# A change to a kernel

A Trainium2 kernel in Tile. Each change is traced through the code before it is run; then its result is given, and at the end why.

## The inputs

From the reference program:

~~~python
D_MODEL = 1024
BATCH = 1
SEQ = 512
DEPTH = 2
N_EVEN = (DEPTH + 1) // 2
N_ODD = DEPTH // 2
EPS = 1e-6
NEG_INF = -1e30
Q_BLOCK = 128
FOX_WIDTH = D_MODEL // 2
FOX_HEAD_DIM = 64
FOX_HEADS = FOX_WIDTH // FOX_HEAD_DIM
SC_WIDTH = D_MODEL - FOX_WIDTH
SC_GROUPS = SC_WIDTH // 64
SC_K = 3
AB_IN = 3 * FOX_WIDTH + FOX_HEADS + 3 * SC_WIDTH
LRU_WIDTH = D_MODEL
LRU_BW = 256
LRU_BLOCKS = LRU_WIDTH // LRU_BW
RG_CONV_K = 4
RG_C = 8.0
RG_MIN_RAD = 0.9
RG_MAX_RAD = 0.999
MEM_LEN = 256
MEM_HEADS = 4
MEM_HEAD_DIM = D_MODEL // MEM_HEADS
D_FF = ((8 * D_MODEL // 3 + 255) // 256) * 256
D_MIX = D_MODEL
POOL_WIDTH = D_MIX // 4
POOL_WINDOWS = (2, 4, 8, 16)
POOL_GROUP_DIM = POOL_WIDTH // len(POOL_WINDOWS)
NSA_WIDTH = D_MIX - POOL_WIDTH
N_Q_HEADS = 8
HEAD_DIM = NSA_WIDTH // N_Q_HEADS
N_KV_GROUPS = 2
HEADS_PER_GROUP = N_Q_HEADS // N_KV_GROUPS
KV_WIDTH = N_KV_GROUPS * HEAD_DIM
N_BRANCHES = 3
CMP_STRIDE = 16
CMP_BLOCK = 2 * CMP_STRIDE
SLC_BLOCK = 64
WINDOW = 512
def setup_inputs(seed=0):
    out = dict(first_inputs(seed))
    for name, value in second_inputs(seed + 1).items():
        if name != "x":
            out[name + "_2"] = value
    return out
def setup_inputs(seed=0):
    import zlib
    import numpy as np
    out = dict(_drawn_inputs(seed))
    spreads = {}
    factors = {'g_mix_post': 2.668,
     'g_cross_pre': 3.039,
     'g_cross_post': 2.722,
     'g_ffn_pre': 2.776,
     'g_ffn_post': 3.911,
     'c_conv_b': 3.164,
     'c_b_a': 39.359,
     'c_b_i': 8.0,
     'pool_scale_2': 22.623,
     'cmp_pos_k_2': 90.331,
     'cmp_k_w1_2': 2.841,
     'cmp_k_w2_2': 2.874,
     'cmp_pos_v_2': 33.072,
     'ln1_b_2': 3.445,
     'b_gate_2': 2.855}
    for name, (base, spread) in spreads.items():
        noise = np.random.default_rng([zlib.crc32(name.encode()), seed]).standard_normal(out[name].shape)
        drawn = base * np.exp(spread * noise) if base else spread * noise
        out[name] = jnp.asarray(drawn.astype(out[name].dtype))
    for name, factor in factors.items():
        out[name] = (out[name] * factor).astype(out[name].dtype)
    return out
~~~

## The kernel

This version passes the check below. Parts that the changes do not touch are left out, as marked.

~~~python
from contextlib import ExitStack
import numpy as np
import concourse.bass as bass
import concourse.tile as tile
from concourse import mybir
from concourse._compat import with_exitstack
F32 = mybir.dt.float32
F32R = mybir.dt.float32r
AF = mybir.ActivationFunctionType
OP = mybir.AluOpType
AX = mybir.AxisListType
P = 128
T = 512
NT = T // P
D = 1024
ND = D // P
DEPTH = 2
MEM = 256
# ... lines 19 to 24 left out
FOXW = 512
HD2 = 96
# ... lines 27 to 29 left out
AHEAD = 4
LOADS = 2
WBUFS = AHEAD + 4
# ... lines 33 to 39 stand in the diff
def _taps(w):
    w = np.asarray(w)
    return w.reshape(w.shape[0], -1, P).transpose(2, 0, 1).reshape(P, -1)
# ... lines 43 to 46 left out
def _params():
# ... lines 48 to 55 left out
        ent.append(((n,), ND, lambda i, n=n: _cols(i[n][0])))
# ... lines 57 to 78 left out
    at, o = {}, 0
    for key, n, _ in ent:
        at[key] = (o, n)
        o += n
    return ent, at, o
def _kt(name, idx, rows, c0, cn):
# ... lines 85 to 90 stand in the diff
def _pack(order, inp):
    out = np.zeros((len(order), P, UNIT), np.float32)
    for u, key in enumerate(order):
        for name, idx, r, rn, c, cn, to_r, to_c in key:
            out[u, to_r:to_r + rn, to_c:to_c + cn] = inp[name][idx][r:r + rn, c:c + cn]
# ... lines 96 to 98 left out
        self.nc, self.pool, self.src, self.order, self.record = nc, pool, src, order, record
        self.loaded, self.split, self.used = 0, 0, 0
        self.stage, self.parts, self.high, self.held = {}, {}, [], set()
        self.behind = lambda: None
# ... lines 103 to 119 left out
            h = pool.tile([P, UNIT], F32R, tag="wh", bufs=WBUFS, name=f"wh{i}")
            l = pool.tile([P, UNIT], F32R, tag="wl", bufs=WBUFS, name=f"wl{i}")
# ... lines 122 to 129 left out
    def boost(self, n=1):
        if not self.record:
            self._low(self.split - 1)
            self._ahead(self.split + n + LOADS, self.split + n)
# ... lines 134 to 136 left out
    def take(self, key, hold=False, ahead=AHEAD):
        i = self.used
        if hold:
            self.held.add(i)
        if self.record:
            self.order.append(key)
            self._ahead(i + 1, i + 1)
        else:
            assert self.order[i] == key, (i, key, self.order[i])
            self._low(i + ahead - 1)
            self._ahead(i + 1 + ahead + LOADS, i + 1 + ahead)
        self._low(i)
        self.used += 1
        self.behind()
        h, l = self.parts.pop(i)
        return (h, l, i) if hold else (h, l)
    def release(self, units):
        self.held -= {u[2] for u in units}
def _run_all(gen):
    try:
        while True:
            next(gen)
    except StopIteration as e:
        return e.value
def _weave(main, fill, rate):
    due = 0.0
    for _ in main:
        due += rate
        while due >= 1.0:
            due -= 1.0
            next(fill, None)
    for _ in fill:
        pass
# ... lines 170 to 174 left out
    def add(self, gen):
        if next(gen, self) is not self:
            self.live.append(gen)
# ... lines 178 to 180 left out
class _Group:
    def __init__(self, core, keysets, rhs, rows, parts):
        self.c, self.rhs, self.rows, self.parts, self.n = core, rhs, rows, parts, len(keysets)
        self.keys = list(zip(*keysets))
        self.at = [(i, j) for i, keys in enumerate(self.keys) for j in range(_width(keys[0]) // P)]
        self.units, self.pss = {}, None
    def step(self, part, k):
        c = self.c
        self.pss = self.pss or [c.ps() for _ in range(self.n)]
        i, j = self.at[k]
        several = len(self.parts) > 1
        if part == 0 and j == 0:
            self.units[i] = [c.W.take(key, True, 0 if several else AHEAD) for key in self.keys[i]]
        (t0, t1), r = self.parts[part], self.rows[k]
        b = [x[:, t0:t1] for x in self.rhs(k)]
        w = slice(P * j, P * j + P)
        for ps, u in zip(self.pss, self.units[i]):
            c.mm3(ps[:, t0:t1], (u[0][:r, w], u[1][:r, w]), b, k == 0, k == len(self.rows) - 1)
        if part == len(self.parts) - 1 and self.at[k + 1:k + 2] != [(i, j + 1)]:
            c.W.release(self.units.pop(i))
# ... lines 201 to 207 stand in the diff
            self.group = _Group(self.c, [self.keys(m) for m in range(self.grouped)], self.rhs, self.rows, ((0, T),))
        self.group.step(0, self.done)
        self.done += 1
    def early(self, chunks, there):
        c, behind = self.c, [None, None]
        for k in chunks + [None, None]:
            while k is not None and not there(k):
                yield "out"
            yield "out"
            last, ready = behind
            if last is not None:
                c.lo(c.hl[:, last], c.y[:, last], c.hh[:, last])
            if k is not None:
                c.hi(c.hh[:, k], c.y[:, k])
            if ready is not None:
                yield "unit"
                self.step()
            behind = [k, last]
    def full(self):
        if self.grouped:
# ... lines 228 to 239 stand in the diff
                at = [(u, slice(P * j, P * j + P)) for u, key in zip(units, self.keys(m)) for j in range(_width(key) // P)]
                for k in range(K):
                    (wh, wl, _), w = at[k]
                    r = self.rows[k]
                    c.mm3(ps[:, t0:t1], (wh[:r, w], wl[:r, w]), [x[:, t0:t1] for x in self.rhs(k)], k == 0, k == K - 1)
# ... lines 245 to 250 left out
    def add(self, m, src, t0, t1):
        c, act = self.c, self.c.nc.scalar.activation
        if self.parts is None:
            self.parts = [c.t("acc", 2), c.t("sq", 2)]
        if m in (0, ND - 1):
            act(self.parts[m > 0][:, t0:t1], src, AF.Square)
            return
        acc, sq = self.parts[0][:, t0:t1], c.t()[:, t0:t1]
        act(sq, src, AF.Square)
        c.nc.gpsimd.tensor_tensor(acc, acc, sq, op=OP.add)
# ... lines 261 to 264 left out
    def tile(self, m, ps, t0, t1):
        c, nc = self.c, self.c.nc
        y, src = c.y[:, m, t0:t1], ps[:, t0:t1]
        if self.summed:
            nc.vector.scalar_tensor_tensor(y, src, 0.5, y, op0=OP.mult, op1=OP.add)
            self.y2.add(m, y, t0, t1)
        else:
            self.y2.add(m, src, t0, t1)
            nc.scalar.activation(y, src, AF.Copy)
    def sums(self, half):
        self.ps = self.c.ps()
# ... lines 276 to 299 left out
        x, hh, hl = c.x[:, k, t0:t1], c.hh[:, k, t0:t1], c.hl[:, k, t0:t1]
# ... lines 301 to 306 left out
class _LayerNorm:
    def __init__(self, core, g, b, scale=None, out=None):
        self.c, self.g, self.b, self.scale, self.out = core, g, b, scale, out
# ... lines 310 to 312 left out
        x, src = c.x[:, m, t0:t1], ps[:, t0:t1]
# ... lines 314 to 320 left out
            mean = c.ps("Y")
# ... lines 322 to 335 left out
        ps = self.ps = c.ps()
# ... lines 337 to 339 left out
        c, nc, ps = self.c, self.c.nc, self.ps
# ... lines 341 to 350 left out
    def steps(self):
        c, nc = self.c, self.c.nc
        rest = None
        for half, (t0, t1) in enumerate(HALVES):
            R, C = self.RC[half][:, :HALF], self.RC[half][:, HALF:]
# ... lines 356 to 377 left out
class _Core:
    def __init__(self, ctx, tc, w, pv, ramp, xT, memT, out, order, record):
# ... lines 380 to 382 left out
        _, at, npv = _params()
        const = ctx.enter_context(tc.tile_pool(name="const", bufs=1))
        main = ctx.enter_context(tc.tile_pool(name="main", bufs=1))
# ... lines 386 to 390 left out
        self.hh = main.tile([P, ND, T], F32R, name="hh")
        self.hl = main.tile([P, ND, T], F32R, name="hl")
        self.y = main.tile([P, ND, T], F32, name="y")
        pvt = const.tile([P, npv], F32, name="pvt")
        self.pv = lambda *key: pvt[:, at[key][0]:at[key][0] + at[key][1]]
        self.memT, self.ramp = memT, ramp
        xv = xT.rearrange("(c p) t -> p c t", p=P)
        self.W = _Weights(nc, wpool, w, order, record)
        self.bg = _Stages()
        self.W.behind = self.bg.tick
# ... lines 401 to 411 left out
        self.ident = self.pv("ident")
# ... lines 413 to 419 left out
    def t(self, tag="t", bufs=5, w=T, dt=F32):
        return self.tmp.tile([P, w], dt, tag=tag, bufs=bufs, name=tag)
    def s(self, w=8):
        return self.tmp.tile([P, 8], F32, tag="s", bufs=24, name="s")[:, :w]
    def ps(self, tag="ps"):
        return self.psum.tile([P, T], F32, tag=tag, bufs=6 if tag == "ps" else 2, name=tag)
    def lo(self, out, src, hi):
        self.nc.vector.tensor_tensor(out, src, hi.bitcast(F32), op=OP.subtract)
    def hi(self, out, src, scale=1.0):
        self.nc.scalar.activation(out, src, AF.Copy, scale=scale)
    def split(self, h, l, src):
        self.hi(h, src)
        self.lo(l, src, h)
    def cut(self, k):
        self.W.boost()
        self.split(self.hh[:, k], self.hl[:, k], self.y[:, k])
    def mm3(self, ps, a, b, start, stop):
        (ah, al), (bh, bl) = a, b
        mm = self.nc.tensor.matmul
        mm(ps, ah, bh, start=start, stop=False)
        mm(ps, ah, bl, start=False, stop=False)
        mm(ps, al, bh, start=False, stop=stop)
    def h(self, k, rows=P, c0=0, c1=T):
        return self.hh[:rows, k, c0:c1], self.hl[:rows, k, c0:c1]
    def lin(self, keys, rhs, rows, M=P, N=T, tag="ps"):
        ps = None
        k, K = 0, len(rows)
        for key in keys:
            yield "unit"
            ps = ps or self.ps(tag)
            wh, wl = self.W.take(key)
            for j in range(_width(key) // P):
                r = rows[k]
                c = slice(P * j, P * j + M)
                self.mm3(ps[:M, :N], (wh[:r, c], wl[:r, c]), rhs(k), k == 0, k == K - 1)
                k += 1
# ... lines 456 to 461 stand in the diff
        self.nc.vector.tensor_tensor(d.rearrange("p (n q) -> p n q", q=P), self.ident[:, None, :].to_broadcast(shape),
                                     col[:, :, None].to_broadcast(shape), op=OP.mult)
        return d
    def spread(self, d):
        ps = self.ps("Y")[:, :d.shape[-1]]
        self.nc.tensor.matmul(ps, self.ones, d, start=True, stop=True)
# ... lines 468 to 470 left out
    def compact(self, ps, accs, n, j0=0):
# ... lines 472 to 481 left out
        ps = self.ps("Y")
# ... lines 483 to 489 left out
        ps = _run_all(products)
        return ps, r, self.spread(d)
    def keep(self, ps, w=T, tag="R", bufs=2):
        r = self.t(tag, bufs)
        self.nc.scalar.activation(r[:, :w], ps[:, :w], AF.Copy)
        return r
    def prenorm(self, g):
        sums = _Squares(self)
        for c in range(ND):
            x = self.x[:, c]
            self.hi(self.hh[:, c], x, g[:, c:c + 1])
            self.nc.vector.scalar_tensor_tensor(self.hl[:, c], x, g[:, c:c + 1], self.hh[:, c].bitcast(F32),
                                                op0=OP.mult, op1=OP.subtract)
            sums.add(c, x, 0, T)
        return sums.parts
    def join(self, products, post, first, hooks={}):
        for m, ps in products.full():
            if m in hooks:
# ... lines 508 to 514 stand in the diff
        def advance(n):
            nonlocal done
            while done < n:
                next(steps)
# ... lines 519 to 534 stand in the diff
            post.spread(1)
# ... lines 536 to 555 stand in the diff
        nc = self.nc
        def hidden(pg, pu, hh, hl, R):
            th, a, b = self.t(), self.t(), self.t()
            g = pg
            if R is not None:
# ... lines 561 to 572 left out
        R = None
        with self.tc.tile_pool(name="ffn", bufs=1) as pool:
# ... lines 575 to 606 left out
TURN, SCORES, VALUES, FILL = 0, 1, 2, 3
HIGH, EXP = 0, 1
MAX, FACTOR, LOW, AFTER = 0, 1, 2, 3
class _Fill:
    def __init__(self, gen):
        self.gen, self.due = gen, 0.0
        self.kind = next(gen, None)
    def step(self):
        self.kind = next(self.gen, None)
    def units(self):
        while self.due >= 1.0 and self.kind == "unit":
            self.due -= 1.0
            self.step()
    def finish(self):
        while self.kind:
            self.step()
def _pipe(jobs, ready=lambda n: None, fills=()):
    live, n = [], 0
    jobs = list(jobs)
    while n < len(jobs) or live:
        work = []
        for fill, due in fills:
# ... lines 629 to 641 left out
        for _, f in sorted(work, key=lambda w: w[0]):
            f()
        n += 1
# ... lines 645 to 651 stand in the diff
        def start():
# ... lines 653 to 658 stand in the diff
            nc.scalar.activation(p, box["s"][:, :n], AF.Exp, bias=m, accum_out=z)
        def factor():
            p = box["p"]
            nc.vector.reciprocal(r, z)
            if gate is not None:
# ... lines 664 to 672 left out
                turned[:] = [self.pool.tile([P, w], F32R, tag=f"pt{x}", name=f"pt{x}") for x in "hl"]
# ... lines 674 to 683 left out
        for _ in range(self.probs - 4):
# ... lines 685 to 691 left out
    def keys(self, turned, k, q0):
        o = self.stride * k
        return [pt[:, o + q0:o + T] for pt in turned]
# ... lines 695 to 706 left out
def fox(c, state):
    nc = c.nc
    name = "ab_w_in"
    with c.tc.tile_pool(name="fox", bufs=1) as pool:
        vh = pool.tile([P, NT, FOXW], F32R, name="vh")
        vl = pool.tile([P, NT, FOXW], F32R, name="vl")
        kz = [[[pool.tile([P, T], F32R, name=f"kz{i}{a}{x}") for x in "hl"] for a in "ab"] for i in range(2)]
# ... lines 714 to 719 left out
        pv = [c.ps() for _ in range(NT)]
        pf = c.ps()
        f0 = 3 * FOXW
        rows = [P] * ND
# ... lines 724 to 737 left out
            ps = c.ps("Y")
# ... lines 739 to 755 left out
            ps = c.ps("Y")
# ... lines 757 to 767 left out
        ps, r, R = c.factor(state, c.lin(c.lin_keys(name, 0, 0), c.h, rows))
        R = c.keep(R)
        Rs = c.t("R", 2)
        nc.scalar.activation(Rs, R, AF.Copy, scale=64 ** -0.5)
# ... lines 772 to 777 left out
        def project(p, ps=None):
# ... lines 779 to 783 left out
            q[p] = [pool.tile([P, T], F32R, tag=f"q{x}", bufs=2, name=f"q{x}") for x in "hl"]
# ... lines 785 to 817 left out
        def filling():
            for p in range(1, 4):
                yield from project(p)
# ... lines 821 to 827 stand in the diff
        at = _Attention(c, pool, 384, NT, 4)
        mv, pt, box = {}, {}, {}
        def moving(h):
            mv[h] = pool.tile([P, T], F32R, tag="mv", bufs=2, name="mv")
            nc.gpsimd.tensor_scalar(mv[h], nmov, c.pv("hm8")[:, h:h + 1], 1.0, op0=OP.mult, op1=OP.mult)
        def job(h, i):
            p, a = divmod(h, 2)
            n = (i + 1) * P
            turned = pt.setdefault(h, [])
            def scores():
                S = c.ps()
                w = slice(i * P, n)
                kh, kl = kz[p % 2][a]
                c.mm3(S[:, :n], (q[p][0][:, w], q[p][1][:, w]), (kh[:, :n], kl[:, :n]), True, False)
                nc.tensor.matmul(S[:, :n], stat[:, w], mv[h][:, :n], start=False, stop=False)
                nc.tensor.matmul(S[:, w], c.identr, c.causal, start=False, stop=True)
                return S
            def values():
                ps = box[h] = c.ps("Y")
# ... lines 847 to 849 left out
            def take():
                half = slice(64 * a, 64 * a + 64)
                nc.scalar.activation(c.y[half, p], box.pop(h)[half], AF.Copy)
                if a == 1:
                    taken.add(p)
            return at.tile(scores, i, n, turned, None, (values, take) if i == NT - 1 else None)
        fill = _Fill(filling())
        jobs = []
# ... lines 858 to 874 left out
        self.h = [pool.tile([P, ND, MEM], F32R, name=f"mem{x}") for x in "hl"]
        src = c.memT.rearrange("(c p) t -> p c t", p=P)
# ... lines 877 to 901 left out
        self.k, self.v, self.raw = {}, {}, {}
# ... lines 903 to 915 left out
        self.raw[h] = [pk]
        pv = []
        for k0 in range(0, ND, 2):
# ... lines 919 to 930 left out
        pk, ts = self.raw[h][0], []
        self.k[h] = [self.pool.tile([P, 2, MEM], F32R, tag=f"k{x}", bufs=2, name=f"k{x}") for x in "hl"]
# ... lines 933 to 942 left out
        pv = self.raw.pop(h)[1]
        self.v[h] = [self.pool.tile([P, 2, MEM], F32R, tag=f"v{x}", bufs=2, name=f"v{x}") for x in "hl"]
# ... lines 945 to 951 left out
def cross(c, l, mem, first, state, pool):
    nc = c.nc
    rows = [P] * ND
# ... lines 955 to 958 left out
            q[h] = [pool.tile([P, 2, T], F32R, tag=f"q{x}", bufs=2, name=f"q{x}") for x in "hl"]
        qh, ql = (x[:, m] for x in q[h])
        t = c.t()
        nc.vector.tensor_tensor(t, ps, Rs, op=OP.mult)
# ... lines 963 to 973 left out
    _, _, R = c.factor(state, between(fill))
    Rs = c.t("R", 2)
    nc.scalar.activation(Rs, R, AF.Copy, scale=1.0 / 16)
    for j, ps in enumerate(first):
        c.bg.add(keep_q(j // 2, j % 2, ps, nc.gpsimd))
        next(fill)
        if j == 1:
# ... lines 981 to 987 stand in the diff
            yield from mem.project(h)
            yield "out"
            c.bg.add(mem.take_k(h))
            c.bg.add(mem.take_v(h))
            done["h"] = h + 1
            if h < 3:
                pss = []
                for m in range(2):
                    pss.append((yield from c.lin(qk(2 * (h + 1) + m), c.h, rows)))
                yield "out"
                for m, ps in enumerate(pss):
                    c.bg.add(keep_q(h + 1, m, ps, nc.vector))
        yield from products.early([0, 1, 2, 3, 4, 5], taken.__contains__)
    at = _Attention(c, pool, T, 2)
    pt, box, taken = {}, {}, set()
    def job(h, i):
        turned = pt.setdefault(h, [])
        def scores():
            S = c.ps()
            w = slice(i * P, i * P + P)
            for m in range(2):
                a = [x[:, m, w] for x in q[h]]
                b = [x[:, m] for x in mem.k[h]]
                c.mm3(S[:, :MEM], a, b, m == 0, m == 1)
            return S
        def values():
            box[h] = [c.ps("Y") for _ in range(2)]
# ... lines 1015 to 1018 left out
        def take():
            for d, ps in enumerate(box.pop(h)):
                nc.scalar.activation(c.y[:, 2 * h + d], ps, AF.Copy)
                taken.add(2 * h + d)
        return at.tile(scores, i, MEM, turned, None, (values, take) if i == NT - 1 else None)
    fill = _Fill(filling())
    jobs = []
# ... lines 1026 to 1032 left out
    fill.due = 2.0
# ... lines 1034 to 1038 left out
def rglru(c, first, state):
    nc = c.nc
    rows = [P] * ND
    with c.tc.tile_pool(name="lru", bufs=1) as pool:
# ... lines 1043 to 1066 left out
                us[b] = [pool.tile([P, 2, T], F32R, tag=f"u{x}", bufs=2, name=f"u{x}") for x in "hl"]
# ... lines 1068 to 1131 left out
        ps, _, R = c.factor(state, c.lin(c.lin_keys("c_w_in", 0, D), c.h, rows))
        R = c.keep(R)
# ... lines 1134 to 1146 left out
        for k in range(4):
            c.cut(k)
            c.bg.tick()
        c.bg.flush()
        for k in range(4, ND):
# ... lines 1152 to 1158 stand in the diff
    rows = [P] * ND
    H = slice(0, HD2)
# ... lines 1161 to 1194 stand in the diff
                ps = pos[H, 16 * half:16 * half + 16, None].to_broadcast([HD2, 16, 31])
                nc.vector.tensor_tensor(t, s, ps, op=OP.add)
                yield
                g = j % 2
                h, lw = (x[H, :, 31 * g:31 * g + 31] for x in ab[half])
                c.hi(h, t)
                yield
                c.lo(lw, t, h)
            def blocks(j0, pos):
                for half in range(2):
                    ab[half] = [cmp.tile([P, 16, 62], F32R, tag=f"b{half}{x}", name=f"b{half}{x}") for x in "hl"]
# ... lines 1206 to 1220 stand in the diff
                nc.vector.scalar_tensor_tensor(s, s, 1.0, x, op0=OP.add, op1=OP.mult)
# ... lines 1222 to 1240 stand in the diff
                    for b in range(4):
                        nc.tensor.matmul(ps[32 * b:32 * b + 32, HD2 * g:HD2 * g + HD2], hg[H, g],
                                         c.pv("cmp_v_w2_2", l)[H], start=True, stop=True)
                yield
                for low in range(2):
                    for g in range(2):
                        for b in range(4):
                            w = c.pv("hm4")[:, b:b + 1]
                            s = ps[:, HD2 * g:HD2 * g + HD2]
                            if low:
                                nc.vector.scalar_tensor_tensor(vc[g][1][:, b], s, w, vc[g][0][:, b].bitcast(F32),
# ... lines 1252 to 1258 stand in the diff
                nc.vector.tensor_tensor(gt, ps[:, 384:408], c.pv("b_gate", l), op=OP.add)
                yield
                c.lo(v[1][:, t], ps[:, :384], v[0][:, t])
                nc.scalar.activation(gt, gt, AF.Tanh, scale=0.5)
                yield
                nc.vector.tensor_scalar(gt, gt, 1.0, 0.5, op0=OP.add, op1=OP.mult)
            def pool_sums(m, ps):
# ... lines 1266 to 1272 left out
                for w, part in ((1, 0), (2, 64)) if m == 0 else ((1, 0), (2, 0), (4, 0), (8, 64)):
                    yield
                    src, dst = z[cur], z[1 - cur]
# ... lines 1276 to 1282 left out
                d = c.t()
                nc.vector.scalar_tensor_tensor(d, win, c.pv("invw")[:, m:m + 1], u, op0=OP.mult, op1=OP.subtract)
# ... lines 1285 to 1294 stand in the diff
                c.bg.add(pool_sums(m, ps))
            def mix(m):
                wh, wl = c.W.take(tuple(("pool_w_2", (l, 2 * m + i), 0, 64, 0, 64, 64 * i, 64 * i) for i in range(2)))
                while m not in pooled:
# ... lines 1299 to 1316 stand in the diff
                                   (name, l, k * P, P, 2176, 24, 0, 384)))
                for t in range(NT):
# ... lines 1319 to 1343 stand in the diff
                    ps = yp[h]
                    w = slice(192 * (br - 1) + HD2 * g, 192 * (br - 1) + HD2 * g + HD2)
                    for k in range(NT):
                        c.mm3(ps[H, k * P:], [x[:, k, w] for x in v], at.keys(turned, k, k * P), b == "s" and k == 0,
# ... lines 1348 to 1375 stand in the diff
                    nc.vector.tensor_tensor(z, z, gates[:, :, 3 * h], op=OP.mult)
# ... lines 1377 to 1390 stand in the diff
                yield [(TURN, turn)]
                yield [(HIGH, lambda: c.hi(pc[0], box["t"])), (LOW, lambda: c.lo(pc[1], box["t"], pc[0]))]
                yield [(VALUES, values)]
            jobs = []
# ... lines 1395 to 1418 stand in the diff
    kinds += [(n, l) for l in range(DEPTH) for n in ("ffn2a", "nsa", "ffn2b")]
    kinds = kinds[:stages]
    def first(i):
# ... lines 1422 to 1424 left out
        lin = c.lin_keys
        if kind == "cross":
            return [lin("w_xq", l, m * P) for m in range(4)]
# ... lines 1428 to 1434 stand in the diff
    state, pss = c.prenorm(pv("g_mix_pre", 0)), None
    pools = ExitStack()
    for i, (kind, l) in enumerate(kinds):
        end = i == len(kinds) - 1
        if kind in ("fox", "rglru"):
            products = fox(c, state) if kind == "fox" else rglru(c, pss, state)
            pool = pools.enter_context(c.tc.tile_pool(name="cross", bufs=1))
            mem = _Memory(c, l, pool)
            post = _Rms(c, pv("g_mix_post", l), pv("g_cross_pre", l))
# ... lines 1444 to 1468 left out
def _build(units, order, record, stages=None):
    import concourse.bacc as _bacc
    nc = _bacc.Bacc("TRN2", target_bir_lowering=False, num_devices=1)
    _, _, npv = _params()
    dram = lambda n, shape, kind="ExternalInput": nc.dram_tensor(n, shape, F32, kind=kind).ap()
    w = dram("w", (units, P, UNIT))
    pv = dram("pv", (P, npv))
# ... lines 1476 to 1483 left out
    ent, at, npv = _params()
    pv = np.zeros((P, npv), np.float32)
# ... lines 1486 to 1492 left out
    order = []
# ... lines 1494 to 1497 left out
~~~

## The check

Each version is built for the chip and then run in the instruction-level simulator with its race detector on. The run must end, and the outputs must be finite and agree with the reference within bounds. A version can fail by a data race, a semaphore race, a deadlock, NaN or inf, wrong values, a read of memory that it has not written, or a refusal by the build. The simulator fills memory that was never written with NaN and refuses most reads of bytes that still belong to an earlier tile. Tile gives a tile its slot at its first write; tiles of one tag take their slots in the order in which the code first writes them, while other ready work may be reordered; a deadlock over slots is found when the kernel is built.

## Change 1, to the kernel above

~~~diff
--- before.py
+++ after.py
@@ -33,7 +33,12 @@
 HALF = T // 2
 HALVES = ((0, HALF), (HALF, T))
 TAIL = 4
+J = dict(pre=(0, 0, 2, 4), post=(0, 1, 0, 5), lead=2, behind=(1, 2, 4), boost=1)
 GROUPED = 2
+PACK = ((0, 0, 96, 0, 0), (1, 64, 32, 0, 96), (1, 0, 64, 1, 0), (2, 0, 64, 1, 64), (2, 64, 32, 2, 96), (3, 0, 96, 2, 0))
+ROWS = [((k * P, P, 0),) for k in range(ND)]
+KV = [1024 + HD2 * s for s in range(4)]
+SW = [c + HD2 * g for c in (1408, 1792) for g in range(2)]
 def _cols(v):
     v = np.asarray(v).reshape(-1)
     return v.reshape(v.size // P, P).T
@@ -85,6 +90,8 @@
     return tuple((name, idx, r, rn, c0, cn, 0, P * j) for j, (r, rn) in enumerate(rows))
 def _full(k0, n, base=0, step=P):
     return [(base + (k0 + j) * step, step) for j in range(n)]
+def _pieces(base, tile):
+    return tuple((base + HD2 * s + f, n, r) for s, f, n, t, r in PACK if t == tile)
 def _width(key):
     w = max(b[7] + b[5] for b in key)
     return w + (-w) % P if w < UNIT else w
@@ -201,7 +208,6 @@
 class _Products:
     def __init__(self, core, keys, rhs, rows, grouped):
         self.c, self.keys, self.rhs, self.rows, self.grouped = core, keys, rhs, rows, grouped
-        self.halved = min(TAIL, WBUFS // len(keys(0)))
         self.done = 0
     def step(self):
         if self.done == 0:
@@ -228,12 +234,12 @@
             while self.done < len(self.rows):
                 self.step()
             yield from enumerate(self.group.pss)
-        for m in range(self.grouped, ND - self.halved):
+        for m in range(self.grouped, ND - TAIL):
             yield m, _run_all(self.c.lin(self.keys(m), self.rhs, self.rows))
     def tail(self):
         c, tiles, K = self.c, {}, len(self.rows)
         for half, (t0, t1) in enumerate(HALVES):
-            for m in range(ND - self.halved, ND):
+            for m in range(ND - TAIL, ND):
                 if half == 0:
                     tiles[m] = c.ps(), [c.W.take(key, True) for key in self.keys(m)]
                 ps, units = tiles[m]
@@ -456,6 +462,9 @@
         return ps
     def lin_keys(self, name, idx, c0, cn=P):
         return [_kt(name, idx, _full(k0, 4), c0, cn) for k0 in (0, 4)]
+    def packed(self, name, idx, cols, tile):
+        return [tuple((name, idx, (k0 + j) * P, P, cols[s] + f, n, 0, P * j + r)
+                      for j in range(4) for s, f, n, t, r in PACK if t == tile) for k0 in (0, 4)]
     def diag(self, col, n):
         d = self.t("diag", 1)[:, :n * P]
         shape = [P, n, P]
@@ -508,7 +517,7 @@
                 hooks[m]()
             post.tile(m, ps, 0, T)
         tail = products.tail()
-        for _ in range(products.halved):
+        for _ in range(TAIL):
             _, m, ps = next(tail)
             post.tile(m, ps, 0, HALF)
         steps, done = post.steps(), 0
@@ -519,16 +528,15 @@
                 self.W.boost()
                 done += 1
         for j, (_, m, ps) in enumerate(tail):
+            advance(J["pre"][j])
             post.tile(m, ps, HALF, T)
-            self.W.boost(2)
+            self.W.boost(J['boost'])
             if j == 0:
                 post.sums(0)
                 post.factors(0)
             elif j == 1:
                 post.spread(0)
-                advance(1)
-            else:
-                advance(2 * j - 1)
+            advance(J["post"][j])
         if first is None:
             post.sums(1)
             post.factors(1)
@@ -536,20 +544,19 @@
             advance(2 * ND + 1)
             return None
         group = _Group(self, first, self.h, [P] * ND, HALVES)
-        behind = {1: post.sums, 2: post.factors, 4: post.spread}
+        behind = dict(zip(J['behind'], (post.sums, post.factors, post.spread)))
         for half in range(2):
             for k in range(ND):
                 n = half * ND + k
-                advance(min(n + 4, ND if n < 5 else 2 * ND + 1))
+                advance(min(n + J['lead'], ND if n <= J['behind'][2] else 2 * ND + 1))
                 group.step(half, k)
                 if half == 0 and k in behind:
                     behind[k](1)
         return group.pss
-    def out(self, name, idx, rows, order, src=None):
-        K = len(order)
-        keys = lambda m: [_kt(name, idx, [rows[k] for k in order[k0:k0 + 4]], m * P, P) for k0 in range(0, K, 4)]
-        src = src or self.h
-        return _Products(self, keys, lambda k: src(order[k], rows[order[k]][1]), [rows[k][1] for k in order], GROUPED)
+    def out(self, name, idx, rows, order):
+        keys = lambda m: [tuple((name, idx, r, n, m * P, P, to, P * j) for j, k in enumerate(order[k0:k0 + 4])
+                                for r, n, to in rows[k]) for k0 in (0, 4)]
+        return _Products(self, keys, lambda k: self.h(order[k]), [P] * ND, GROUPED)
     def ffn_keys(self, l, gate, up, j):
         return [self.lin_keys(name, l, c0 + j * P) for name, c0 in (gate, up)]
     def ffn(self, l, gate, up, down, first, sums, done, post, nxt):
@@ -645,7 +652,7 @@
 class _Attention:
     def __init__(self, core, pool, stride, chunks, probs=5):
         self.c, self.pool, self.stride, self.chunks, self.probs = core, pool, stride, chunks, probs
-    def tile(self, scores, i, n, turned, gate=None, last=None):
+    def tile(self, scores, i, n, turned, gate=None, last=None, aside=lambda: None):
         c, nc = self.c, self.c.nc
         m, z, r = c.s(1), c.s(1), c.s(1)
         box = {}
@@ -653,6 +660,7 @@
             box["s"] = scores()
         def largest():
             nc.vector.tensor_reduce(m, box["s"][:, :n], axis=AX.X, op=OP.max, negate=True)
+            aside()
         def exp():
             p = box["p"] = self.pool.tile([P, n], F32, tag=f"p{n}" if self.chunks == 2 else "p",
                                               bufs=self.probs, name="p")
@@ -821,7 +829,7 @@
                 yield from short(p)
             yield from products.early(order[:-1], taken.__contains__)
         order, taken = [4, 5, 6, 7, 0, 1, 2, 3], {4, 5, 6, 7}
-        products = c.out("ab_w_out", 0, _full(0, ND), order)
+        products = c.out("ab_w_out", 0, ROWS, order)
         _run_all(project(0, ps))
         _run_all(short(0))
         c.bg.flush()
@@ -981,7 +989,7 @@
             c.bg.add(mem.take_k(0))
     _run_all(fill)
     c.bg.add(mem.take_v(0))
-    products = c.out("w_xo", l, _full(0, ND), list(range(ND)))
+    products = c.out("w_xo", l, ROWS, list(range(ND)))
     done = {"h": 1}
     def filling():
         for h in range(1, 4):
@@ -1152,7 +1160,7 @@
             c.W.boost()
             nc.vector.tensor_tensor(c.y[:, k], c.y[:, k], tt[k], op=OP.mult)
             c.split(c.hh[:, k], c.hl[:, k], c.y[:, k])
-    return c.out("c_w_out", 0, _full(0, ND), list(range(ND)))
+    return c.out("c_w_out", 0, ROWS, list(range(ND)))
 def nsa(c, l, first, post, nxt):
     nc = c.nc
     name = "w_in_2"
@@ -1161,34 +1169,49 @@
     scale = HD2 ** -0.5
     with c.tc.tile_pool(name="nsa", bufs=1) as pool:
         pair = lambda shape, n: [pool.tile(shape, F32R, name=f"{n}{x}") for x in "hl"]
-        kk = {b: pair([P, 2, T], f"k{b}") for b in "sw"}
+        ks, kw = pair([P, 2, 32 + T], "ks"), pair([P, 2, T], "kw")
         v = pair([P, NT, 384], "v")
-        kc = pair([P, 2, 32], "kc")
         vc = [pair([P, NT, HD2], f"vc{g}") for g in range(2)]
         gates = pool.tile([P, NT, 24], F32, name="gates")
-        ypool = pool.tile([P, 2, T], F32, name="ypool")
-        col = {"kc": 1024, "vc": 1216, "s": 1408, "w": 1792}
-        hkeys = lambda c0: c.lin_keys(name, l, c0, HD2)
+        hg = [pool.tile([P, 2, 32], F32, name=f"hg{j}") for j in range(2)]
+        for x in hg:
+            nc.gpsimd.memset(x, 0.0)
+        products = c.out("w_out_2", l, [_pieces(256 + 4 * HD2 * g, t) for g in range(2) for t in range(3)]
+                         + [((0, P, 0),), ((P, P, 0),)], [6, 7, 0, 1, 2, 3, 4, 5])
         q = {}
-        def keep(b, g):
-            ps = yield from c.lin(hkeys(col[b] + HD2 * g), c.h, rows)
+        def keep(t, ps=None):
+            if ps is None:
+                ps = yield from c.lin(c.packed(name, l, SW, t), c.h, rows)
+            to = [([x[f:f + n, s % 2, 32:] for x in ks] if s < 2 else [x[f:f + n, s % 2] for x in kw], ps[r:r + n])
+                  for s, f, n, u, r in PACK if u == t]
             def take():
                 yield
-                c.hi(kk[b][0][H, g], ps[H])
-                yield
-                c.lo(kk[b][1][H, g], ps[H], kk[b][0][H, g])
+                for (h, lw), src in to:
+                    c.hi(h, src)
+                yield
+                for (h, lw), src in to:
+                    c.lo(lw, src, h)
             c.bg.add(take())
-        def queries(h):
-            ps = yield from c.lin(hkeys(256 + HD2 * h), c.h, rows, tag="Y")
+        def queries(j):
+            g, t = divmod(j, 3)
+            cols = [256 + HD2 * (4 * g + s) for s in range(4)]
+            ps = yield from c.lin(c.packed(name, l, cols, t), c.h, rows, tag="Y")
             yield "out"
-            q[h] = [pool.tile([P, T], F32R, tag=f"q{x}", bufs=2, name=f"q{x}") for x in "hl"]
-            c.hi(q[h][0][H], ps[H], scale)
-            nc.vector.scalar_tensor_tensor(q[h][1][H], ps[H], scale, q[h][0][H].bitcast(F32),
-                                           op0=OP.mult, op1=OP.subtract)
+            to = []
+            for s, f, n, u, r in PACK:
+                if u == t:
+                    h = 4 * g + s
+                    if h not in q:
+                        q[h] = [pool.tile([P, T], F32R, tag=f"q{x}", bufs=3, name=f"q{x}") for x in "hl"]
+                    to.append(([x[f:f + n] for x in q[h]], ps[r:r + n]))
+            for (h, lw), src in to:
+                c.hi(h, src, scale)
+            for (h, lw), src in to:
+                nc.vector.scalar_tensor_tensor(lw, src, scale, h.bitcast(F32), op0=OP.mult, op1=OP.subtract)
         with c.tc.tile_pool(name="cmp", bufs=1) as cmp:
             raw, ab = c.y, {}
-            for j in range(4):
-                nc.scalar.activation(raw[H, j], first[j][H], AF.Copy)
+            for s, f, n, t, r in PACK:
+                nc.scalar.activation(raw[f:f + n, s], first[t][r:r + n], AF.Copy)
             def block(j, pos, half):
                 t = c.t()[H, :496].rearrange("p (l n) -> p l n", n=31)
                 s = raw[H, j].rearrange("p (n l) -> p l n", l=16)[:, :, half:half + 31]
@@ -1206,15 +1229,17 @@
                     for g in range(2):
                         c.bg.add(block(j0 + g, pos, half))
                         yield
-            def compress(n, then):
-                keys = [_kt(n, l, _full(l0, 4, 0, HD2), 0, HD2) for l0 in range(0, 32, 4)]
-                rhs = lambda i: [x[H, i % 16] for x in ab[i // 16]]
-                ps = yield from c.lin(keys, rhs, [HD2] * 32, M=HD2, N=62)
-                c.bg.add(gelu(ps, then))
-            def gelu(ps, then):
-                x, s, th = ps[H, :62], c.t()[H, :62], c.t()[H, :62]
-                hg = cmp.tile([P, 2, 32], F32, tag="hg", bufs=2, name="hg")
-                nc.vector.memset(hg, 0.0)
+            def compress(n, to, then):
+                ps = c.ps()
+                for l0 in range(0, 32, 4):
+                    yield "unit"
+                    wh, wl = c.W.take(_kt(n, l, _full(l0, 4, 0, HD2), 0, HD2))
+                    for i in range(l0, l0 + 4):
+                        w = slice(P * (i - l0), P * (i - l0) + HD2)
+                        c.mm3(ps[:62, :HD2], [x[H, i % 16] for x in ab[i // 16]], (wh[H, w], wl[H, w]), i == 0, i == 31)
+                c.bg.add(gelu(ps[:62, :HD2], to, then))
+            def gelu(x, to, then):
+                s, th, y = (c.t()[:62, :HD2] for _ in range(3))
                 yield
                 nc.scalar.activation(s, x, AF.Square, scale=GELU_C ** 0.5)
                 yield
@@ -1222,19 +1247,24 @@
                 yield
                 nc.scalar.activation(th, s, AF.Tanh, scale=GELU_S)
                 yield
-                nc.vector.scalar_tensor_tensor(hg[H, :, :31], th.rearrange("p (g n) -> p g n", g=2), 1.0,
-                                               x.rearrange("p (g n) -> p g n", g=2), op0=OP.add, op1=OP.mult)
-                yield
-                yield from then(hg)
+                nc.vector.scalar_tensor_tensor(y, th, 1.0, x, op0=OP.add, op1=OP.mult)
+                yield
+                ps = c.ps()
+                nc.tensor.transpose(ps[H, :62], y, c.ident[:62, :62])
+                yield
+                nc.scalar.activation(to[H, :, :31], ps[H, :62].rearrange("p (g n) -> p g n", g=2), AF.Copy)
+                yield
+                yield from then(to)
             def keys_out(hg):
                 ps = c.ps()
                 nc.tensor.matmul(ps[H, :64], c.pv("cmp_k_w2_2", l)[H], hg[H].rearrange("p g n -> p (g n)"),
                                  start=True, stop=True)
                 yield
                 src = ps[H, :64].rearrange("p (g n) -> p g n", g=2)
-                c.hi(kc[0][H], src, 0.5)
-                yield
-                nc.vector.scalar_tensor_tensor(kc[1][H], src, 0.5, kc[0][H].bitcast(F32), op0=OP.mult, op1=OP.subtract)
+                c.hi(ks[0][H, :, :32], src, 0.5)
+                yield
+                nc.vector.scalar_tensor_tensor(ks[1][H, :, :32], src, 0.5, ks[0][H, :, :32].bitcast(F32),
+                                               op0=OP.mult, op1=OP.subtract)
             def values_out(hg):
                 ps = c.ps()
                 for g in range(2):
@@ -1252,7 +1282,7 @@
                                                                op0=OP.mult, op1=OP.subtract)
                             else:
                                 c.hi(vc[g][0][:, b], s, w)
-                    yield
+                        yield
             def values(t, ps):
                 gt = gates[:, t]
                 c.hi(v[0][:, t], ps[:, :384])
@@ -1285,10 +1315,11 @@
                 nc.vector.tensor_tensor(d[:, :16], win[:, :16], c.pv("rc16")[:, 16 * m:16 * m + 16], op=OP.mult)
                 nc.vector.tensor_tensor(d[:, :16], d[:, :16], u[:, :16], op=OP.subtract)
                 yield
-                dd = pooled[m] = [cmp.tile([P, T], F32R, tag=f"d{x}", name=f"d{x}") for x in "hl"]
+                dd = [cmp.tile([P, T], F32R, tag=f"d{x}", name=f"d{x}") for x in "hl"]
                 c.hi(dd[0], d)
                 yield
                 c.lo(dd[1], d, dd[0])
+                pooled[m] = dd
             pooled = {}
             def pools(m):
                 ps = yield from c.lin(c.lin_keys(name, l, m * P), c.h, rows)
@@ -1299,18 +1330,15 @@
                     c.bg.tick()
                 ps = c.ps()
                 c.mm3(ps, (wh[:, :P], wl[:, :P]), pooled[m], True, True)
-                nc.scalar.activation(ypool[:, m], ps, AF.Copy, scale=c.pv("pool_scale", l)[:, m:m + 1])
-            def one():
-                yield from keep("s", 0)
-                yield from pools(0)
-                yield from keep("w", 0)
-                yield from keep("s", 1)
+                nc.scalar.activation(c.y[:, 6 + m], ps, AF.Copy, scale=c.pv("pool_scale", l)[:, m:m + 1])
             def two():
                 mix(0)
                 yield from pools(1)
-                yield from keep("w", 1)
                 yield from queries(0)
             c.bg.add(blocks(0, c.pv("cmp_pos_k_2", l)))
+            _run_all(keep(0, first[3]))
+            _run_all(keep(1))
+            _run_all(keep(2))
             pv = [c.ps() for _ in range(NT)]
             for k in range(ND):
                 wh, wl = c.W.take(((name, l, k * P, P, 1600, 192, 0, 0), (name, l, k * P, P, 1984, 192, 0, 192),
@@ -1319,25 +1347,40 @@
                     c.mm3(pv[t][:, :408], c.h(k, P, t * P, t * P + P), (wh[:, :408], wl[:, :408]), k == 0, k == ND - 1)
             for t in range(NT):
                 c.bg.add(values(t, pv[t]))
-            _weave(one(), compress("cmp_k_w1_2", keys_out), 1.0)
+            _weave(pools(0), compress("cmp_k_w1_2", hg[0], keys_out), 4.0)
             c.bg.add(blocks(2, c.pv("cmp_pos_v_2", l)))
-            _weave(two(), compress("cmp_v_w1_2", values_out), 1.3)
+            _weave(two(), compress("cmp_v_w1_2", hg[1], values_out), 2.0)
             mix(1)
             c.bg.flush()
         with c.tc.tile_pool(name="attend", bufs=1) as ap:
             at = _Attention(c, ap, 384, NT)
-            pt, yp = {}, {}
+            pt, yp, es, taken = {}, {}, {}, {6, 7}
+            adds = c.pv("cadd").rearrange("p (t n) -> p t n", n=32)
             def job(h, b, i):
                 g = h // 4
                 n = (i + 1) * P
                 br = {"s": 1, "w": 2}[b]
                 turned = pt.setdefault((h, b), [])
+                box = {}
                 def scores():
-                    S = c.ps()
+                    S = box["s"] = c.ps()
                     w = slice(i * P, n)
-                    c.mm3(S[:, :n], [x[H, w] for x in q[h]], [x[H, g, :n] for x in kk[b]], True, False)
+                    qt = [x[H, w] for x in q[h]]
+                    kt, o = ([x[H, g] for x in kw], 0) if b == "w" else ([x[H, g] for x in ks], 32)
+                    if b == "s" and i == 0:
+                        es[h] = ap.tile([P, NT, 32], F32, tag="e", bufs=2, name="e")
+                        c.mm3(S[:, 160:192], [x[H, T - P:] for x in q[h]], [x[:, :32] for x in kt], True, True)
+                    if i == NT - 1:
+                        kt, o = [x[:, o:] for x in kt], 0
+                    c.mm3(S[:, :o + n], qt, [x[:, :o + n] for x in kt], True, False)
+                    S = S[:, o:o + n]
                     nc.tensor.matmul(S[:, w], c.identr, c.causal, start=False, stop=True)
                     return S
+                def aside():
+                    if b == "s" and i < NT - 1:
+                        S = box["s"][:, :320].rearrange("p (t n) -> p t n", n=160)[:, :, :32]
+                        ts = slice(0, NT, NT - 1) if i == 0 else slice(i, i + 1)
+                        nc.vector.tensor_tensor(es[h][:, ts], S if i == 0 else S[:, :1], adds[:, ts], op=OP.add)
                 def values():
                     if b == "s":
                         yp[h] = c.ps("Y")
@@ -1348,28 +1391,27 @@
                               b == "w" and k == NT - 1)
                 def take():
                     if b == "w":
-                        nc.scalar.activation(c.y[H, h], yp[h][H], AF.Copy)
+                        for s, f, m, t, r in PACK:
+                            if s == h % 4:
+                                nc.scalar.activation(c.y[r:r + m, 3 * g + t], yp[h][f:f + m], AF.Copy)
+                        if h % 4:
+                            taken.add(3 * g + h % 4 - 1)
                 gate = gates[:, i, 3 * h + br:3 * h + br + 1]
-                return at.tile(scores, i, n, turned, gate, (values, take) if i == NT - 1 else None)
+                return at.tile(scores, i, n, turned, gate, (values, take) if i == NT - 1 else None, aside)
             def compressed(h):
                 g = h // 4
-                e = ap.tile([P, NT, 32], F32, tag="e", bufs=2, name="e")
-                ef = e.rearrange("p t n -> p (t n)")
                 m, z = c.s(4), c.s(4)
                 bc = lambda x: x[:, :, None].to_broadcast([P, NT, 32])
                 pc = [ap.tile([P, P], F32R, tag=f"pc{x}", bufs=2, name=f"pc{x}") for x in "hl"]
                 box = {}
-                def scores():
-                    S = box["s"] = c.ps()
-                    for i in range(NT):
-                        c.mm3(S[:, 32 * i:32 * i + 32], [x[H, i * P:i * P + P] for x in q[h]],
-                              [x[H, g] for x in kc], True, True)
                 def largest():
-                    nc.vector.tensor_tensor(ef, box["s"][:, :P], c.pv("cadd"), op=OP.add)
+                    e = box["e"] = es[h]
+                    box["f"] = e.rearrange("p t n -> p (t n)")
                     nc.vector.tensor_reduce(m, e, axis=AX.X, op=OP.max)
                     nc.vector.tensor_tensor(e, e, bc(m), op=OP.subtract)
                 def factor():
-                    nc.vector.tensor_tensor(ef, ef, c.pv("cmul"), op=OP.mult)
+                    e = box["e"]
+                    nc.vector.tensor_tensor(box["f"], box["f"], c.pv("cmul"), op=OP.mult)
                     nc.vector.tensor_reduce(z, e, axis=AX.X, op=OP.add)
                     nc.vector.tensor_scalar(z, z, 1e-30, None, op0=OP.max)
                     nc.vector.reciprocal(z, z)
@@ -1377,14 +1419,13 @@
                     nc.vector.tensor_tensor(e, e, bc(z), op=OP.mult)
                 def turn():
                     box["t"] = c.ps()[:, :P]
-                    nc.tensor.transpose(box["t"], ef, c.ident)
+                    nc.tensor.transpose(box["t"], box["f"], c.ident)
                 def values():
                     for i in range(NT):
                         c.mm3(yp[h][H, i * P:i * P + P], [x[:, i] for x in vc[g]], pc, False, False)
-                yield [(SCORES, scores)]
                 yield [(MAX, largest)]
                 yield []
-                yield [(EXP, lambda: nc.scalar.activation(ef, ef, AF.Exp))]
+                yield [(EXP, lambda: nc.scalar.activation(box["f"], box["f"], AF.Exp))]
                 yield []
                 yield [(AFTER, factor)]
                 yield []
@@ -1395,24 +1436,16 @@
             for h in range(8):
                 s, w = ([job(h, b, i) for i in range(NT)] for b in "sw")
                 jobs += s + [compressed(h)] + w + [iter(())]
-            def chain(gens):
-                for g in gens:
-                    yield from g
-            qs = _Fill(chain(queries(h) for h in range(1, 8)))
-            qs.step()
-            _pipe(jobs, fills=[(qs, lambda n: n % 5 == 0)])
+            def filling():
+                for j in range(1, 6):
+                    yield from queries(j)
+                yield from products.early([6, 7, 0, 1, 2, 3, 4], taken.__contains__)
+            qs = _Fill(filling())
+            due = lambda n: n < 60 and n // 10 != 2 and n % 5 == 1 or (0.3 if 60 < n < 78 else 0)
+            _pipe(jobs, fills=[(qs, due)])
+            c.cut(5)
             qs.finish()
-        with c.tc.tile_pool(name="mix", bufs=1) as mix:
-            ph, pl = (mix.tile([P, 2, T], F32R, name=f"p{x}") for x in "hl")
-            for m in range(2):
-                c.split(ph[:, m], pl[:, m], ypool[:, m])
-            for k in range(8):
-                c.W.boost()
-                c.split(c.hh[H, k], c.hl[H, k], c.y[H, k])
-            def src(k, r):
-                return c.h(k, r) if k < 8 else (ph[:, k - 8], pl[:, k - 8])
-            table = [(256 + HD2 * h, HD2) for h in range(8)] + [(0, P), (P, P)]
-            return c.join(c.out("w_out_2", l, table, [8, 9] + list(range(8)), src), post, nxt)
+        return c.join(products, post, nxt)
 def _program(c, stages):
     pv = c.pv
     kinds = [("fox", 0), ("cross", 0), ("ffn1", 0), ("rglru", 1), ("cross", 1), ("ffn1", 1)]
@@ -1428,7 +1461,7 @@
         if kind == "rglru":
             return [lin("c_w_in", 0, m * P) for m in range(4)]
         if kind == "nsa":
-            return [lin("w_in_2", l, c0, HD2) for c0 in (1024, 1120, 1216, 1312)]
+            return [c.packed("w_in_2", l, KV, t) for t in range(3)] + [c.packed("w_in_2", l, SW, 0)]
         gate, up = (("w_ffn_gu", 0), ("w_ffn_gu", DFF)) if kind == "ffn1" else (
             (f"ffn{1 + (kind == 'ffn2b')}_w_{n}_2", 0) for n in ("gate", "up"))
         return [keys for j in range(2) for keys in c.ffn_keys(l, gate, up, j)]
~~~

### Trace

1. Hunks in order.
- Constants `J`, `PACK`, `ROWS`, `KV`, `SW`; `_pieces` and `packed` build weight keys.
- `halved` becomes `TAIL`; held `wh`/`wl` slots.
- `join`: advance counts, `boost` 1, lead 2.
- `out`: eight chunks, two units.
- `aside` hook after `tensor_reduce`.
- `nsa`: `ks` [P,2,544], `hg` in the outer pool, `q` bufs 3, packed `keep`/`queries`/`raw`.
- `compress` swaps operands; `gelu` adds a transpose and a `ps` tile.
- `pooled[m]` set later; `mix` writes `c.y[:, 6+m]`; weave rates.
- Scores carry the compressed columns; `es` (tag `e`); packed `take`; `early`, `cut(5)`.
- `first` for nsa: four packed keysets.

2. Does `PACK` cover everything? Tile 0 rows: 0:96 (s0), 96:128 (s1 64:96). Tile 1: 0:64 (s1), 64:128 (s2 0:64). Tile 2: 0:96 (s3), 96:128 (s2 64:96). Each segment gets 0:96 and each tile 128 rows. Every key's width is 384+128 = 512, so four k-chunks per unit. `_pieces` maps weight row `base+96s+f` to row `r`, and `take` copies `yp[h][f:f+m]` to `c.y[r:r+m, 3g+t]`: the same map. `SW` is 1408, 1504, 1792, 1888, the old columns.

3. Are the shifted operands legal? Starts are 0, 64, 96. `c.lo(lw, src, h)` has `src` in PSUM at 96 and `h` in SBUF at 64. The Trainium skill (VectorE: DVE Perf Modes) limits the start-partition refusal and the hang to SBUF inputs; here one input is PSUM, one SBUF. The `hg` memset is GpSimd on SBUF, written before `keys_out` reads column 31.

4. `TAIL`: the tail holds 4 × 2 = 8 units for every `out` product, equal to `WBUFS` = 8; nsa drops from three units to two. The ffn's product lines are left out.

5. `join`: is chunk n written before `group.step`? Seventeen steps serve sixteen chunks, and `rest = None` points to one trailing step; the body is left out. n=0: steps already at 5. n=5: 7. n=7: 9, the first step past `ND`, after `spread(1)` at k=4. n=15: 17. `n <= 4` equals the old `n < 5`. `advance(2)` and `advance(4)` come after `spread(0)` at j=1. The counts fit a one-step trail exactly.

6. PSUM `ps` (6 slots) in the cmp phase. `first[0..2]` are freed by the `raw` copies. Each `take()` does hi at tick 1 and lo at tick 2, and each `lin` gives two ticks, so `first[3]` ends in `keep(1)` and that tile in `keep(2)`. At k=0 of `pv`: four tiles plus `keep(2)`'s, 5. `values` issues its last PSUM read at the first `compress` take. Later the two compress tiles, `pools`, transpose and `keys_out` tiles overlap at most four at a time on the printed lines. `gelu` has at most two `t` tiles live (s/th, then th/y); the head of `pool_sums` is left out.

7. Does `compress("cmp_v…")` read `ab[0]` early? `blocks(2)` adds g0 at once and g1 at tick 1; g1's lo is issued at tick 2. `pool_sums(0)` is added with one take left in the first weave, so `mix(0)` gives its take plus at least two loop ticks (the last two hi, then lo with `pooled[m] = dd`), and compress's own take is tick 4 at the earliest. The read follows. `ab[1]` is first read at the fifth take. The moved `pooled` line also puts `c.lo(dd[1]…)` before `mm3`.

8. New `compress`: stationary [96,62], moving [96,96], out `ps[:62,:96]`, the transpose of the old product, start at i=0, stop at i=31. `transpose(ps[H,:62], y, ident[:62,:62])` turns [62,96] back in fp32, and the copy fills `to[H,:,:31]`. On a 62-column float32r stationary operand the Trainium skill does not say.

9. Scores for b="s". i=0: group A writes columns 160:192 from q tile 3 and stops; group B starts on 0:160. The Trainium skill (PSUM — Partial Sum Buffer) says a start clears bits over the bank, not data, so A's result stays readable; nothing accumulates on it again. The causal matmul adds on 32:160, bits set by B. i=1: 288 columns, i=2: 416, i=3: offset dropped, 512, one bank. `aside` at i=0 reads 0:32 and 160:192 into `es` tiles 0 and 3 (`slice(0,4,3)`); i=1, 2 read 0:32. `box["s"]` in `job` is the unsliced tile. All four tiles of `es` are written, and `ks[H,:,:32]` comes from `keys_out` before the flush.

10. `compressed(h)` starts at n=10h+4 with `largest`. The last `aside` belongs to the job started at 10h+2, two ticks earlier. Its `values` moves from 10h+13 to 10h+12 and needs `yp[h]` from the job started at 10h+3. The stage list of `tile` and the body of `_pipe` are left out, so neither margin can be counted.

11. `q` slots (3). `due` fires at 1, 6, 11, 16, 31, 36, 41, 46, 51, 56: ten units for five `queries`. queries(1) ends after 6, completes head 1 (needed at 10), takes slot 3 for q2. queries(2) after 16: q3 needs q0, last read at 8. queries(3) after 36: q4 and q5 need q1 (18) and q2 (28); head 4 starts at 40. queries(4) after 46: q6 needs q3 (38). queries(5) after 56: q7 needs q4 (48); head 6 starts at 60. Never a fourth live tile. Tag `Y` (2): one `yp` lives about six ticks in ten, plus one queries tile.

12. `early` overwrites `hh[6,7,0..4]` only after the last queries matmul, by order in `filling`. `taken` gets tile 0 at h%4=1 (s0, s1), tile 1 at 2 (s1, s2), tile 2 at 3 (s2, s3): each complete. `cut(5)` follows the pipe; `early` makes seven steps, `full` the eighth on chunk 5. The group holds two `ps` slots from n>60, leaving four for scores and turns, whose lifetimes are in unseen lines; the compressed score tile is gone.

13. SBUF per partition: `ks` +512 B, `kc` −512 B, `ypool` −4096 B, `q` +4096 B, `hg` 512 B now outlives cmp; the `mix` pool is gone. Growth is 512 B at most.

14. No fault follows from the printed lines. The open points, by rank: the tick margin for `yp[h]` and `es` (step 10), `ps` pressure under `early` (step 12), the 62-column stationary (step 8). The riskiest new access is `aside` reading columns 160:192 after a second start in that bank; it is closed by `c.mm3(S[:, 160:192], …, True, True)` finishing before the second group, which writes only `:o + n` = 160 columns. The version is expected to pass.

Verdict before the run: it passes the check (chance of passing: 66 in 100).

### Result

The version passed the check.

## Why change 1 passed

A near version read memory that it had not written, or went out of bounds:

~~~text
RuntimeError: Attempt to read data for sbuf tensor dl_18803 (id: 3263) accessed memory that's potentially conflicting with
  - ptl_2043 (line 681, id: 394)
~~~

From that version to this one:

~~~diff
--- before.py
+++ after.py
@@ -1316,8 +1316,9 @@
                 nc.vector.tensor_tensor(d[:, :16], d[:, :16], u[:, :16], op=OP.subtract)
                 yield
-                dd = pooled[m] = [cmp.tile([P, T], F32R, tag=f"d{x}", name=f"d{x}") for x in "hl"]
+                dd = [cmp.tile([P, T], F32R, tag=f"d{x}", name=f"d{x}") for x in "hl"]
                 c.hi(dd[0], d)
                 yield
                 c.lo(dd[1], d, dd[0])
+                pooled[m] = dd
             pooled = {}
             def pools(m):
~~~

The most fragile place is the hand-over of the pooled pair from the background generator `pool_sums` to `mix`. `mix` spins `while m not in pooled: c.bg.tick()` and then issues `c.mm3(ps, …, pooled[m], True, True)`, which reads both `dd[0]` and `dd[1]`. The rule comes from the code and from how Tile tracks dependencies: a read is ordered only after writes traced before it. With `pooled[m] = dd` after `c.lo(dd[1], d, dd[0])`, the loop ends only once both halves are traced.

The near version publishes at `dd = pooled[m] = [...]`, one `yield` before `c.lo`. The loop exits after the `c.hi` tick and `mm(ps, ah, bl, …)` reads `dd[1]` with no writer. That tile is the message's `dl_18803` (name `d{x}`); it meets bytes tied to `ptl_2043`, a `pt{x}` tile of another pool. The message does not say whether `mix(0)` or `mix(1)` read it.

The early assignment also stands in the kernel before the change. There `pools(0)` sat in `one()` with two more `keep` calls behind it, and `pools(1)` had `keep("w", 1)` and `queries(0)` behind it; their `take` ticks likely finished `pool_sums` before `mix`. The change took the `keep` calls out from behind both, and with them their ticks; `queries(0)` still follows `pools(1)`. On a chip the matmul would likely read stale low halves (not run).

The trace in hindsight. Step 7 decided it: "The moved `pooled` line also puts `c.lo(dd[1]…)` before `mm3`", the very line the near version lacks, though given one sentence. Its count "two loop ticks" rested on left-out lines of `pool_sums` and the body of `tick`; more ticks only widen its margin. Steps 4 (ffn product), 5, 6, 10 and 12 rested on left-out lines. The pass settles, for the build and the simulator only, the `es` and `yp[h]` margins of step 10, the `ps` pressure of step 12, the 62-column stationary of step 8 and the space of step 13.

To carry over. When a change removes or moves work that ticks a background generator, check that every flag or dict entry a consumer polls is set after the generator's last write to the tiles it hands over, not at their allocation, unless the background is flushed before the consumer reads them.
